# A change to a kernel

A Trainium2 kernel in Tile for eight cores. Each change is traced through the code before it is run; then its result is given, and at the end why.

## The inputs

From the reference program:

~~~python
D_MODEL = 1024
BATCH = 1
SEQ = 256
DEPTH = 2
N_MIXERS = 2
N_POOL_LAYERS = (DEPTH + 1) // 2
N_MOBA_LAYERS = DEPTH // 2
POOL_WINDOWS = (2, 4, 8, 16)
N_POOL_GROUPS = len(POOL_WINDOWS)
POOL_GROUP = D_MODEL // N_POOL_GROUPS
HEAD_DIM = 64
N_HEADS = D_MODEL // HEAD_DIM
MOBA_BLOCK = 256
MOBA_TOPK = 3
Q_CHUNK = 128
NUM_BUCKETS = 32
MAX_DISTANCE = 1024
D_FF = 4 * D_MODEL
EPS = 1e-6
kernel_name = "hybrid_pool_moba_adaln_block"
_drawn_inputs = setup_float32
def setup_float32(seed: int = 0) -> dict:
    key = jax.random.key(0)
    ks = jax.random.split(key, 16)
    f32 = jnp.float32
    D = D_MODEL
    nrm = lambda k, shape, s: jax.random.normal(k, shape, f32) * s
    return {
        "x": nrm(ks[0], (BATCH, SEQ, D), 1.0),
        "c": nrm(ks[1], (BATCH, D), 1.0),
        "rel_bias": nrm(ks[2], (NUM_BUCKETS, N_HEADS), 0.5),
        "w_mod": nrm(ks[3], (DEPTH, D, 6 * D), 0.5 * D ** -0.5),
        "b_mod": nrm(ks[4], (DEPTH, 6 * D), 0.02),
        "norm_mix": 1.0 + nrm(ks[5], (DEPTH, D), 0.02),
        "norm_mlp": 1.0 + nrm(ks[6], (DEPTH, D), 0.02),
        "w_pool": nrm(ks[7], (N_POOL_LAYERS, N_POOL_GROUPS, POOL_GROUP, POOL_GROUP), POOL_GROUP ** -0.5),
        "pool_scale": 1.0 + nrm(ks[8], (N_POOL_LAYERS, D), 0.05),
        "w_qkv": nrm(ks[9], (N_MOBA_LAYERS, D, 3 * D), D ** -0.5),
        "w_o": nrm(ks[10], (N_MOBA_LAYERS, D, D), D ** -0.5),
        "w_up": nrm(ks[11], (DEPTH, D, D_FF), D ** -0.5),
        "w_down": nrm(ks[12], (DEPTH, D_FF, D), D_FF ** -0.5),
        "norm_final": 1.0 + nrm(ks[13], (D,), 0.02),
    }
def setup_float32(seed=0):
    import zlib
    import numpy as np
    out = dict(_drawn_inputs(seed))
    spreads = {}
    factors = {'norm_mix': 8.0,
     'norm_mlp': 4.482,
     'pool_scale': 4.186,
     'norm_final': 7.333,
     'rel_bias': 5.39}
    for name, (base, spread) in spreads.items():
        noise = np.random.default_rng([zlib.crc32(name.encode()), seed]).standard_normal(out[name].shape)
        drawn = base * np.exp(spread * noise) if base else spread * noise
        out[name] = __import__('jax').numpy.asarray(drawn.astype(out[name].dtype))
    for name, factor in factors.items():
        out[name] = (out[name] * factor).astype(out[name].dtype)
    return out
def setup_inputs():
    return {k: jnp.asarray(v).astype(jnp.bfloat16) for k, v in setup_float32(0).items()}
~~~

## The kernel

This version passes the check below. Lines that stand in the diff are not repeated here, as marked.

~~~python
import ml_dtypes
import numpy as np
import concourse.bass as bass
from concourse import mybir
F32 = mybir.dt.float32
BF16 = mybir.dt.bfloat16
ALU = mybir.AluOpType
ACT = mybir.ActivationFunctionType
AX = mybir.AxisListType
P = 128
EPS = 1e-6
NEG = -30000.0
WINDOWS = (2, 4, 8, 16)
BUCKET_STARTS = list(range(16)) + [16, 21, 27, 35, 46, 59, 77, 99, 128, 166, 216]
def input_shard_spec():
    ax = ("core_a", "core_b", "hbm")
    return {
        "x": (None, None, ("core_a", "core_b")),
        "rel_bias": (None, ax),
        "norm_mix": (None, ("core_a", "core_b")),
        "norm_mlp": (None, ax),
        "pool_scale": (None, ax),
        "norm_final": (ax,),
        "w_pool": (None, ("core_a", "core_b"), None, "hbm"),
        "w_o": (None, None, ax),
        "w_up": (None, None, ax),
        "w_down": (None, ax, None),
    }
def _pool_bands():
    out = np.zeros((4, P, 3, P), np.float32)
    for g, w in enumerate(WINDOWS):
        m = np.zeros((256, 256), np.float32)
        for t in range(256):
            lo = max(0, t + 1 - w)
            m[lo : t + 1, t] = 1.0 / (t + 1 - lo)
            m[t, t] -= 1.0
        out[g, :, 0] = m[:P, :P]
        out[g, :, 1] = m[P:, P:]
        out[g, :, 2] = m[:P, P:]
    return out.astype(ml_dtypes.bfloat16)
def _bucket_onehot():
    oh = np.zeros((33, 384), np.float32)
    starts = np.array(BUCKET_STARTS)
    for n in range(384):
        d = 255 - n
        if d < 0:
            oh[32, n] = NEG
        else:
            oh[np.searchsorted(starts, d, side="right") - 1, n] = 1.0
    return oh.astype(ml_dtypes.bfloat16)
def kernel(tc, ins, outs):
    nc = tc.nc
    out = outs[0]
    sp, act, dve, pe, pool_e = nc.sync, nc.scalar, nc.vector, nc.tensor, nc.gpsimd
    act.add_instruction(mybir.InstLoadActFuncSet(name=nc.get_next_instruction_name(), act_func_set_id=6, engine=mybir.EngineType.Activation, ins=[], outs=[]))
    pid, pid_v, pid_t = sp.partition_id(), dve.partition_id(), pe.partition_id()
    bands_d = nc.inline_tensor(_pool_bands().reshape(4 * P, 3 * P), name="pool_bands")
    onehot_d = nc.inline_tensor(_bucket_onehot(), name="bucket_onehot")
    sync_dep = mybir.DependencyInfo(mybir.DependencyClass.Sync, mybir.DependencyReason.DATA)
    with (
        tc.sbuf_pool(name="sb", bufs=1) as sb,
        tc.tile_pool(name="dr", bufs=1, space=bass.MemoryType.DRAM) as dr,
        tc.psum_pool(name="ps_big", bufs=2) as ps_big,
        tc.psum_pool(name="ps_dn", bufs=2) as ps_dn,
        tc.psum_pool(name="ps_s", bufs=3) as ps_s,
        tc.psum_pool(name="ps_w", bufs=1) as ps_w,
        tc.manual_schedule(),
    ):
        def T(name, shape, dt=BF16):
            return sb.tile(shape, dt, name=name)
        big = lambda shape, dt=F32: ps_big.tile(shape, dt, name="big", tag="big")
        small = lambda name, shape, dt=F32: ps_s.tile(shape, dt, name=name, tag="small")
        xp = T("xp", [P, 2, 256])
        wm = {
            "0a": [T(f"wm0a{i}", [P, 4, 256]) for i in range(2)],
            "0b": [T(f"wm0b{i}", [P, 4, 384]) for i in range(2)],
            "1a": [T(f"wm1a{i}", [P, 4, 256]) for i in range(2)],
            "1b": [T(f"wm1b{i}", [P, 4, 512]) for i in range(2)],
        }
        wup = [[T(f"wup{l}_{i}", [P, 8, 256]) for i in range(2)] for l in range(2)]
        wdn = [[T(f"wdn{l}_{i}", [P, 2, 1024]) for i in range(2)] for l in range(2)]
        wqkv = [T(f"wqkv{i}", [P, 8, P]) for i in range(3)]
        wo = T("wo", [P, 8, P])
        wpl = T("wpl", [P, 2, P])
        band = T("band", [P, 3, P])
        crow = T("crow", [P, 8])
        prm = T("prm", [21, P])
        nfb = T("nfb", [P, P])
        oneh = T("oneh", [33, 384])
        rel = T("rel", [33, 2])
# ... lines 91 to 111 stand in the diff
        def load_dn(l, i, *after):
            src = ins["w_down"][l].rearrange("(k p) n -> p k n", p=P)
            gated(sp.dma_start(out=wdn[l][i][:], in_=src[:, 2 * i : 2 * i + 2, :]), *after)
# ... lines 115 to 127 stand in the diff
        pool_e.affine_select(out=aib[:], in_=onesf[:], pattern=[[1, P]], compare_op=ALU.is_equal, fill=0.0, base=-(P - 1), channel_multiplier=1)
# ... lines 129 to 138 stand in the diff
        m_w = {"0a": 2, "0b": 3, "1a": 2, "1b": 4}
        m_s = {k: T(f"mod{k}_s", [P, w], F32) for k, w in m_w.items()}
        m_r = {k: T(f"mod{k}_r", [P, 8, w], F32) for k, w in m_w.items()}
        st_s, st_r = T("st_s", [P, 2], F32), T("st_r", [P, 8, 2], F32)
        hw = [[P, 130], [P, P]]
        h_s = [msg(f"h{i}", hw) for i in range(3)]
        h_r = [rcv(f"h{i}", hw) for i in range(3)]
        q_s = [[T(f"q{i}_s{h}", [1, P], F32) for h in range(2)] for i in range(3)]
        q_r = [[T(f"q{i}_r{h}", [8, P], F32) for h in range(2)] for i in range(3)]
        d_s = [msg(f"d{i}", [[P, 1024]] * 2) for i in range(2)]
        d_r = [rcv(f"d{i}", [[P, P]] * 2) for i in range(2)]
        o_s, o_r = msg("o", [[P, P]] * 2), rcv("o", [[P, P]] * 2)
        f_s, f_r = msg("f", [[P, 65]] * 2, F32), rcv("f", [[P, 65]] * 2, F32)
        all_r = [st_r, *m_r.values(), *[t for r in (*h_r, *q_r, *d_r, o_r, f_r) for t in r]]
        with tc.collective(replica_groups=[list(range(8))], shared_outs=[t[:] for t in all_r], sems=len(all_r)) as cc:
            sems = dict(zip([id(t) for t in all_r], cc.sems))
            incs = {}
            def send(r, s, **pattern):
                pattern = pattern or dict(repeat="R p f -> S p R f")
                incs[id(r)] = cc.remote_dma_broadcast_einops(r[:], s[:], remote_sem=sems[id(r)], **pattern)
            def recv(r):
                cc.wait_inc(sems[id(r)], incs[id(r)], acquire=[r[:]])
            def gather(r, s, **pattern):
                send(r, s, **pattern)
                recv(r)
# ... lines 164 to 169 stand in the diff
            dve.tensor_scalar(e_c[:], e_c[:], 1.0, None, ALU.add)
            dve.reciprocal(e_c[:], e_c[:])
# ... lines 172 to 182 stand in the diff
                for t in range(nt):
                    for k in range(8):
                        pe.matmul(mp[:, t, :], wm[key][k // 4][:, k % 4, t * P : (t + 1) * P], chl[:, k, :], start=k == 0, stop=k == 7)
# ... lines 186 to 225 stand in the diff
            recv(m_r["0a"])
# ... lines 227 to 259 stand in the diff
                pe.matmul(rp[:], onesf[0:8, :], q_r[i][h][:], start=True, stop=True)
# ... lines 261 to 324 stand in the diff
                recv(r)
                y = small("red", [P, P])
# ... lines 327 to 453 stand in the diff
            shift(2, mo1[:, 3:4])
            g2b = T("g2b", [P, P], F32)
# ... lines 456 to 483 stand in the diff
                xj = T(f"xj{h}", [P, P], F32)
                dve.tensor_tensor(x4[:], y[:], g2b[:], ALU.mult)
                dve.tensor_tensor(x4[:], x4[:], x3T[h][:], ALU.add)
                act.activation(xj[:], x4[:], ACT.Square, scale=1.0 / 32, accum_out=f_s[h][:, 64:65])
                dve.tensor_tensor(half(f_s[h][:, 0:64]), x4[:], nfb[:], ALU.mult)
                send(f_r[h], f_s[h])
            for h in range(2):
                recv(f_r[h])
                rs = T(f"rsf{h}", [P, 1], F32)
                dve.tensor_reduce(rs[:], f_r[h][:, :, 64], AX.X, ALU.add)
                rstd_of(rs[:], rs[:])
# ... lines 495 to 500 stand in the diff
~~~

## The check

Each version is built for the chip and then run in the instruction-level simulator with its race detector on. The run must end, and the outputs must be finite and agree with the reference within bounds. A version can fail by a data race, a semaphore race, a deadlock, NaN or inf, wrong values, a read of memory that it has not written, or a refusal by the build. The simulator fills memory that was never written with NaN and refuses most reads of bytes that still belong to an earlier tile. Tile gives a tile its slot at its first write; tiles of one tag take their slots in the order in which the code first writes them, while other ready work may be reordered; a deadlock over slots is found when the kernel is built.

## Change 1, to the kernel above

~~~diff
--- before.py
+++ after.py
@@ -91,21 +91,15 @@
         def gated(load, *after):
             for a in after:
                 tc.add_manual_dep(load.ins, a.ins.name, sync_dep, reason="keeps the DMA queue short for the exchanges")
+        act.dma_start(out=xp[:], in_=ins["x"][0].rearrange("(h p) d -> p h d", p=P))
         act.dma_start(out=crow[:], in_=ins["c"][0].rearrange("(p k) -> p k", p=P))
-        act.dma_start(out=xp[:], in_=ins["x"][0].rearrange("(h p) d -> p h d", p=P))
+        pool_e.dma_start(out=prm[0:4, :], in_=ins["norm_mix"].rearrange("l (b f) -> (l b) f", f=P))
+        pool_e.dma_start(out=prm[4:6, :], in_=ins["norm_mlp"][:, :])
+        pool_e.dma_start(out=prm[6:7, :], in_=ins["pool_scale"][:, :])
         def load_mod(key, l, col, n, *after):
             src = ins["w_mod"][l].rearrange("(p k) n -> p k n", p=P)
             for i in range(2):
                 gated(sp.dma_start(out=wm[key][i][:], in_=src[:, 4 * i : 4 * i + 4, bass.ds(col + pid * n, n)]), *after)
-        load_mod("0a", 0, 1024, 256)
-        act.dma_start(out=prm[0:4, :], in_=ins["norm_mix"].rearrange("l (b f) -> (l b) f", f=P))
-        act.dma_start(out=prm[4:6, :], in_=ins["norm_mlp"][:, :])
-        act.dma_start(out=prm[6:7, :], in_=ins["pool_scale"][:, :])
-        load_mod("0b", 0, 3072, 384)
-        sp.dma_start(out=band[:].rearrange("p a b -> p (a b)"), in_=bands_d[bass.ds((pid // 2) * P, P), :])
-        sp.dma_start(out=prm[7:9, :], in_=ins["b_mod"][0, bass.ds(1024 + (pid // 2) * 256, 256)].rearrange("(b f) -> b f", f=P))
-        sp.dma_start(out=prm[9:21, :], in_=ins["b_mod"].rearrange("l (j d) -> (l j) d", d=1024)[:, bass.ds(pid * P, P)])
-        act.dma_start(out=wpl[:], in_=ins["w_pool"][0, 0].rearrange("(b p) o -> p b o", p=P))
         def load_up(l, i, *after):
             src = ins["w_up"][l].rearrange("(k p) n -> p k n", p=P)
             gated(sp.dma_start(out=wup[l][i][:], in_=src[:, :, 256 * i : 256 * (i + 1)]), *after)
@@ -115,13 +109,21 @@
         def load_qkv(i, *after):
             src = ins["w_qkv"][0].rearrange("(k p) n -> p k n", p=P)
             gated(sp.dma_start(out=wqkv[i][:], in_=src[:, :, bass.ds(i * 1024 + pid * P, P)]), *after)
+        load_mod("0a", 0, 1024, 256)
+        load_mod("0b", 0, 3072, 384)
+        sp.dma_start(out=band[:].rearrange("p a b -> p (a b)"), in_=bands_d[bass.ds((pid // 2) * P, P), :])
+        sp.dma_start(out=prm[7:9, :], in_=ins["b_mod"][0, bass.ds(1024 + (pid // 2) * 256, 256)].rearrange("(b f) -> b f", f=P))
+        sp.dma_start(out=prm[9:21, :], in_=ins["b_mod"].rearrange("l (j d) -> (l j) d", d=1024)[:, bass.ds(pid * P, P)])
+        sp.dma_start(out=wpl[:], in_=ins["w_pool"][0, 0].rearrange("(b p) o -> p b o", p=P))
         load_up(0, 0)
+        sp.dma_start(out=rel[0:32, :], in_=ins["rel_bias"][:, :])
+        sp.dma_start(out=oneh[:], in_=onehot_d[:, :])
         onesf, idf = T("onesf", [P, P], F32), T("idf", [P, P], F32)
         idb, aib = T("idb", [P, P]), T("aib", [P, P])
-        junk = T("junk", [P, 512])
+        junk = T("junk", [P, 256])
         ones1 = T("ones1", [P, 1])
         epsc = T("epsc", [P, 1], F32)
-        hm = T("hm", [P, 2], F32)
+        vz = [T(f"vz{h}", [P, 384]) for h in range(2)]
         dve.memset(junk[:], 0.0)
         pool_e.memset(onesf[:], 1.0)
         pool_e.affine_select(out=idf[:], in_=onesf[:], pattern=[[-1, P]], compare_op=ALU.is_equal, fill=0.0, base=0, channel_multiplier=1)
@@ -129,10 +131,13 @@
         dve.memset(ones1[:], 1.0 / 1024)
         dve.memset(epsc[:], EPS)
         dve.tensor_copy(idb[:], idf[:])
-        warm_ps = ps_w.tile([P, 512], F32, name="warm")
+        dve.memset(rel[32:33, :], 1.0)
+        dve.memset(vz[0][:], 0.0)
+        dve.memset(vz[1][:], 0.0)
+        warm_ps = ps_w.tile([P, 256], F32, name="warm")
         def warm(n):
             for _ in range(n):
-                pe.matmul(warm_ps[:], junk[:, 0:P], junk[:], start=True, stop=True)
+                pe.matmul(warm_ps[:], junk[:, 0:P], junk[:, 0:256], start=True, stop=True)
         msg = lambda n, shapes, dt=BF16: [T(f"{n}_s{h}", sh, dt) for h, sh in enumerate(shapes)]
         rcv = lambda n, shapes, dt=BF16: [T(f"{n}_r{h}", [P, 8, w], dt) for h, (_, w) in enumerate(shapes)]
         half = lambda ap: ap.bitcast(BF16)
@@ -164,6 +169,11 @@
             def rstd_of(dst, ms):
                 act.activation(dst, ms, ACT.Ln, bias=epsc[0 : ms.shape[0]])
                 act.activation(dst, dst, ACT.Exp, scale=-0.5)
+            xsq = [T(f"xsq{h}", [P, 256], F32) for h in range(2)]
+            act.activation(xsq[0][:], xp[:, 0, :], ACT.Square, scale=2048.0**-0.5, accum_out=st_s[:, 0:1])
+            dve.scalar_tensor_tensor(xsq[1][:], xp[:, 1, :], 1.0 / 2048, xp[:, 1, :], ALU.mult, ALU.mult, accum_out=st_s[:, 1:2])
+            send(st_r, st_s)
+            warm(10)
             e_c, ca = T("e_c", [P, 8], F32), T("ca", [P, 8], F32)
             chl = T("chl", [P, 8, 2])
             act.activation(e_c[:], crow[:], ACT.Exp, scale=-1.0)
@@ -172,11 +182,6 @@
             dve.tensor_tensor(ca[:], crow[:], e_c[:], ALU.mult)
             dve.tensor_copy(chl[:, :, 0], ca[:])
             dve.tensor_tensor(chl[:, :, 1], ca[:], chl[:, :, 0], ALU.subtract)
-            xsq = T("xsq", [P, 256], F32)
-            for h in range(2):
-                act.activation(xsq[:], xp[:, h, :], ACT.Square, scale=2048.0**-0.5, accum_out=st_s[:, h : h + 1])
-            send(st_r, st_s)
-            warm(6)
             def modulation(key):
                 nt = m_w[key]
                 mp = small("mp", [P, nt, 2])
@@ -186,40 +191,37 @@
                 done = dve.tensor_reduce(m_s[key][:], mp[:], AX.X, ALU.add)
                 send(m_r[key], m_s[key])
                 return done
+            prm_ps = small("prm_ps", [P, 22], BF16)
+            pe.transpose(prm_ps[:, 0:21], prm[:], idb[0:21, 0:21])
+            xT = [T(f"xT{h}", [P, P], F32) for h in range(2)]
+            xt_ps = []
+            for h in range(2):
+                t = small("xt", [P, P])
+                pe.matmul(t[:], xp[:, h, bass.ds((pid_t % 2) * P, P)], idb[:], start=True, stop=True)
+                xt_ps.append(t)
+            act.copy(xT[0][:], xt_ps[0][:])
             modulation("0a")
             recv(st_r)
             xrs = T("xrs", [P, 2], F32)
             dve.tensor_reduce(xrs[:], st_r[:].rearrange("p r h -> p h r"), AX.X, ALU.add)
             rstd_of(xrs[:], xrs[:])
+            act.copy(xT[1][:], xt_ps[1][:])
             bandn = T("bandn", [P, 3, P])
             for i, h in ((0, 0), (1, 1), (2, 0)):
                 dve.tensor_scalar(bandn[:, i, :], band[:, i, :], xrs[:, h : h + 1], None, ALU.mult)
-            xT = [T(f"xT{h}", [P, P], F32) for h in range(2)]
-            for h in range(2):
-                t = small("xt", [P, P])
-                pe.matmul(t[:], xp[:, h, bass.ds((pid_t % 2) * P, P)], idb[:], start=True, stop=True)
-                act.copy(xT[h][:], t[:])
-            prm_ps = small("prm_ps", [P, 22], BF16)
-            pe.transpose(prm_ps[:, 0:21], prm[:], idb[0:21, 0:21])
             prmT, prm1 = T("prmT", [P, 21], F32), T("prm1", [P, 21], F32)
             dve.tensor_copy(prmT[:], prm_ps[:, 0:21])
             dve.tensor_scalar(prm1[:], prmT[:], 1.0, None, ALU.add)
             z = [T(f"z{h}", [P, 2, P]) for h in range(2)]
-            for h in range(2):
-                z_ps = big([P, 2, P])
-                for b in range(2):
-                    xb = lambda hh: xp[:, hh, b * P : (b + 1) * P]
-                    if h == 0:
-                        pe.matmul(z_ps[:, b, :], xb(0), bandn[:, 0, :], start=True, stop=True)
-                    else:
-                        pe.matmul(z_ps[:, b, :], xb(1), bandn[:, 1, :], start=True, stop=False)
-                        pe.matmul(z_ps[:, b, :], xb(0), bandn[:, 2, :], start=False, stop=True)
-                if h == 0:
-                    act.copy(z[h][:], z_ps[:])
-                else:
-                    dve.tensor_copy(z[h][:], z_ps[:])
-            sent0b = modulation("0b")
-            load_up(0, 1, sent0b)
+            xb = lambda h, b: xp[:, h, b * P : (b + 1) * P]
+            z_ps = [big([P, 2, P]) for _ in range(2)]
+            for b in range(2):
+                pe.matmul(z_ps[0][:, b, :], xb(0, b), bandn[:, 0, :], start=True, stop=True)
+            for b in range(2):
+                pe.matmul(z_ps[1][:, b, :], xb(1, b), bandn[:, 1, :], start=True, stop=False)
+                pe.matmul(z_ps[1][:, b, :], xb(0, b), bandn[:, 2, :], start=False, stop=True)
+            act.copy(z[0][:], z_ps[0][:])
+            dve.tensor_copy(z[1][:], z_ps[1][:])
             vecs = lambda key: m_r[key][:].rearrange("p r t -> p (r t)").rearrange("p (j s) -> p j s", s=8)
             own = lambda key, a, b: vecs(key)[:, a:b, bass.ds(pid_v, 1)].rearrange("p j o -> p (j o)")
             sc = T("scales", [P, 8], F32)
@@ -227,33 +229,44 @@
             wpls = T("wpls", [P, 2, P])
             dve.tensor_tensor(sc[:, 0:2], vecs("0a")[:, 0, bass.ds(2 * (pid_v // 2), 2)], prm1[:, 7:9], ALU.add)
             dve.tensor_tensor(sc[:, 0:2], sc[:, 0:2], prmT[:, 0:2], ALU.mult)
-            for b in range(2):
-                dve.tensor_scalar(wpls[:, b, :], wpl[:, b, :], sc[:, b : b + 1], None, ALU.mult)
+            act.activation(wpls[:, 0, :], wpl[:, 0, :], ACT.Copy, scale=sc[:, 0:1])
+            dve.tensor_scalar(wpls[:, 1, :], wpl[:, 1, :], sc[:, 1:2], None, ALU.mult)
             dve.scalar_tensor_tensor(sc[:, 2:3], own("0a", 1, 2), prmT[:, 11:12], prmT[:, 6:7], ALU.add, ALU.mult)
+            sent0b = modulation("0b")
             def shift(i, col):
                 dve.tensor_copy(h_s[i][0][:, 128:129], col)
                 dve.tensor_tensor(h_s[i][0][:, 129:130], col, h_s[i][0][:, 128:129], ALU.subtract)
             x1 = [T(f"x1_{h}", [P, P], F32) for h in range(2)]
+            sq = [[T(f"sq{i}_{h}", [P, P]) for h in range(2)] for i in range(3)]
             for h in range(2):
                 y = small("y0", [P, P])
                 for b in range(2):
                     pe.matmul(y[:], wpls[:, b, :], z[h][:, b, :], start=b == 0, stop=b == 1)
                 dve.scalar_tensor_tensor(x1[h][:], y[:], sc[:, 2:3], xT[h][:], ALU.mult, ALU.add)
+                act.activation(sq[0][h][:], x1[h][:], ACT.Square)
+            def send_q(i):
+                for h in range(2):
+                    s_ps = small("ssq", [1, P])
+                    pe.matmul(s_ps[:], ones1[:], sq[i][h][:], start=True, stop=True)
+                    act.copy(q_s[i][h][:], s_ps[:])
+                    send(q_r[i][h], q_s[i][h], repeat="R p f -> S (R p) f")
+            send_q(0)
+            warm(4)
             recv(m_r["0b"])
             mo0 = T("mo0", [P, 3], F32)
             dve.tensor_tensor(mo0[:], own("0b", 0, 3), prmT[:, 12:15], ALU.add)
             dve.scalar_tensor_tensor(sc[:, 3:4], mo0[:, 1:2], 1.0, prmT[:, 4:5], ALU.add, ALU.mult)
             shift(0, mo0[:, 0:1])
-            def send_h(i, h, xn, scol):
-                done = act.activation(h_s[i][h][:, 0:P], xn[:], ACT.Copy, scale=scol)
-                send(h_r[i][h], h_s[i][h])
-                sq = T(f"sq{i}_{h}", [P, P])
-                dve.tensor_tensor(sq[:], xn[:], xn[:], ALU.mult)
-                s_ps = small("ssq", [1, P])
-                pe.matmul(s_ps[:], ones1[:], sq[:], start=True, stop=True)
-                dve.tensor_copy(q_s[i][h][:], s_ps[:])
-                send(q_r[i][h], q_s[i][h], repeat="R p f -> S (R p) f")
-                return done
+            dve.tensor_scalar(h_s[0][0][:, 0:P], x1[0][:], sc[:, 3:4], None, ALU.mult)
+            send(h_r[0][0], h_s[0][0])
+            hB = act.activation(h_s[0][1][:], x1[1][:], ACT.Copy, scale=sc[:, 3:4])
+            send(h_r[0][1], h_s[0][1])
+            load_up(0, 1, sent0b)
+            load_dn(0, 0, hB)
+            load_dn(0, 1)
+            load_mod("1a", 1, 0, 256)
+            load_qkv(0)
+            load_qkv(1)
             def rstd_bc(i, h):
                 recv(q_r[i][h])
                 rp = small("rp", [P, P])
@@ -261,64 +274,53 @@
                 bc = T(f"rb{i}_{h}", [P, P], F32)
                 rstd_of(bc[:], rp[:])
                 return bc
-            sent = [send_h(0, h, x1[h], sc[:, 3:4]) for h in range(2)]
-            load_dn(0, 0, sent[1])
-            load_dn(0, 1)
-            load_mod("1a", 1, 0, 256)
-            load_qkv(0)
-            load_qkv(1)
-            act.dma_start(out=rel[0:32, :], in_=ins["rel_bias"][:, :])
-            act.dma_start(out=oneh[:], in_=onehot_d[:, :])
-            nf = ins["norm_final"][:].rearrange("(o d) -> o d", o=1)
-            act.dma_start(out=nfb[:], in_=nf.to_broadcast([P, P]))
-            dve.memset(rel[32:33, :], 1.0)
-            dve.memset(hm[:], 0.0)
-            dve.memset(hm[0:64, 0:1], 0.125)
-            dve.memset(hm[64:128, 1:2], 0.125)
+            vec = small("vec", [2, 384])
+            pe.matmul(vec[:], rel[:], oneh[:], start=True, stop=True)
+            vec_s = T("vec_s", [2, 384])
+            act.copy(vec_s[:], vec[:])
             warm(6)
-            def up_mm(l, i, h):
-                w = 130 if h == 0 else P
-                us = []
+            def up(l, i):
+                bu = T(f"bu{l}", [P, 4], F32)
+                a = [T(f"a{l}_{h}", [P, 4, P]) for h in range(2)]
+                t = [T(f"ut{l}_{h}", [P, 4, P], F32) for h in range(2)]
+                r = [T(f"ur{l}_{h}", [P, 4, P]) for h in range(2)]
+                bc = [None, None]
                 for g in range(2):
-                    u = big([P, 2, w])
-                    for f in range(2):
-                        for k in range(8):
-                            pe.matmul(u[:, f, :], wup[l][g][:, k, f * P : (f + 1) * P], h_r[i][h][:, k, :], start=k == 0, stop=k == 7)
-                    if g == 0:
-                        us.append(rstd_bc(i, h))
-                    us.append(u)
-                return us
-            def up_ev(l, h, us, bu):
-                bc = us[0]
-                a = T(f"a{l}_{h}", [P, 4, P])
-                t = T(f"ut{l}_{h}", [P, 4, P], F32)
-                r = T(f"ur{l}_{h}", [P, 4, P])
-                for g in range(2):
-                    u = us[1 + g]
-                    s = slice(2 * g, 2 * g + 2)
-                    if h == 0:
-                        dve.tensor_reduce(bu[:, s], u[:, :, 128:130], AX.X, ALU.add)
-                    dve.tensor_tensor(t[:, s, :], u[:, :, 0:P], bc[:].unsqueeze(1).to_broadcast([P, 2, P]), ALU.mult)
-                    act.activation(r[:, 2 * g, :], t[:, 2 * g, :], ACT.Relu, bias=bu[:, 2 * g : 2 * g + 1])
-                    dve.tensor_scalar(r[:, 2 * g + 1, :], t[:, 2 * g + 1, :], bu[:, 2 * g + 1 : 2 * g + 2], 0.0, ALU.add, ALU.max)
-                    dve.tensor_tensor(a[:, s, :], r[:, s, :], r[:, s, :], ALU.mult)
+                    for h in range(2):
+                        if g == 0:
+                            recv(h_r[i][h])
+                        u = big([P, 2, 130 if h == 0 else P])
+                        for f in range(2):
+                            for k in range(8):
+                                pe.matmul(u[:, f, :], wup[l][g][:, k, f * P : (f + 1) * P], h_r[i][h][:, k, :], start=k == 0, stop=k == 7)
+                            if g == 0 and f == 0:
+                                bc[h] = rstd_bc(i, h)
+                        s, f0, f1 = slice(2 * g, 2 * g + 2), 2 * g, 2 * g + 1
+                        if h == 0:
+                            dve.tensor_reduce(bu[:, s], u[:, :, 128:130], AX.X, ALU.add)
+                        dve.tensor_tensor(t[h][:, s, :], u[:, :, 0:P], bc[h][:].unsqueeze(1).to_broadcast([P, 2, P]), ALU.mult)
+                        act.activation(r[h][:, f0, :], t[h][:, f0, :], ACT.Relu, bias=bu[:, f0 : f0 + 1])
+                        dve.tensor_scalar(r[h][:, f1, :], t[h][:, f1, :], bu[:, f1 : f1 + 1], 0.0, ALU.add, ALU.max)
+                        dve.tensor_tensor(a[h][:, s, :], r[h][:, s, :], r[h][:, s, :], ALU.mult)
                 return a
-            def down(l, h, a):
-                for q in range(2):
-                    y = ps_dn.tile([P, 512], F32, name="dn", tag="dn")
+            def down(l, h, a, mid=None):
+                for q in range(4):
+                    y = ps_dn.tile([P, 256], F32, name="dn", tag="dn")
                     if l == 0:
-                        for m in range(4):
+                        for m in range(2):
                             for f in range(4):
-                                pe.matmul(y[:, m * P : (m + 1) * P], wdn[0][f // 2][:, f % 2, (4 * q + m) * P : (4 * q + m + 1) * P], a[:, f, :], start=f == 0, stop=f == 3)
+                                c = (2 * q + m) * P
+                                pe.matmul(y[:, m * P : (m + 1) * P], wdn[0][f // 2][:, f % 2, c : c + P], a[h][:, f, :], start=f == 0, stop=f == 3)
                     else:
                         for f in range(4):
-                            pe.matmul(y[:], a[:, f, :], wdn[1][f // 2][:, f % 2, 512 * q : 512 * (q + 1)], start=f == 0, stop=f == 3)
-                    dst = d_s[l][h][:, 512 * q : 512 * (q + 1)]
-                    if q == 0:
-                        act.copy(dst, y[:])
+                            pe.matmul(y[:], a[h][:, f, :], wdn[1][f // 2][:, f % 2, 256 * q : 256 * (q + 1)], start=f == 0, stop=f == 3)
+                    dst = d_s[l][h][:, 256 * q : 256 * (q + 1)]
+                    if q % 2 == 0:
+                        done = act.copy(dst, y[:])
                     else:
-                        act.copy(dst[:, 0:256], y[:, 0:256])
-                        done = dve.tensor_copy(dst[:, 256:512], y[:, 256:512])
+                        dve.tensor_copy(dst, y[:])
+                    if q == 1 and mid is not None:
+                        mid()
                 send(d_r[l][h], d_s[l][h], rearrange="R p (S f) -> S p R f")
                 return done
             def reduce8(r):
@@ -327,127 +329,129 @@
                 for k in range(8):
                     pe.matmul(y[:], idb[:], r[:, k, :], start=k == 0, stop=k == 7)
                 return y
-            bu0 = T("bu0", [P, 4], F32)
-            a0 = []
-            for h in range(2):
-                recv(h_r[0][h])
-                a0.append(up_ev(0, h, up_mm(0, 0, h), bu0))
-            modulation("1a")
-            vec = small("vec", [2, 384])
-            pe.matmul(vec[:], rel[:], oneh[:], start=True, stop=True)
-            dA = down(0, 0, a0[0])
+            a0 = up(0, 0)
+            dA = down(0, 0, a0)
             load_qkv(2, dA)
-            vec_s = T("vec_s", [2, 384])
-            dve.tensor_copy(vec_s[:], vec[:])
             vec_d = dr.tile([2, 384], BF16, name="vec_d")
-            act.dma_start(out=vec_d[:], in_=vec_s[:])
+            sp.dma_start(out=vec_d[:], in_=vec_s[:])
             hank = T("hank", [P, 2, 256])
             va = vec_d[:]
-            act.dma_start(out=hank[:], in_=bass.AP(va.tensor, va.offset, [[1, P], [384, 2], [1, 256]]))
-            down(0, 1, a0[1])
+            sp.dma_start(out=hank[:], in_=bass.AP(va.tensor, va.offset, [[1, P], [384, 2], [1, 256]]))
+            down(0, 1, a0, lambda: modulation("1a"))
+            warm(2)
             recv(m_r["1a"])
             mo1 = T("mo1", [P, 6], F32)
-            dve.tensor_tensor(mo1[:, 0:2], own("1a", 0, 2), prmT[:, 15:17], ALU.add)
             nm1 = T("nm1", [P, 1], F32)
             dve.tensor_copy(nm1[:], prmT[:, 2:4][:, bass.ds(pid_v % 2, 1)])
+            dve.tensor_tensor(mo1[:, 0:2], own("1a", 0, 2), prmT[:, 15:17], ALU.add)
             dve.scalar_tensor_tensor(sc[:, 4:5], mo1[:, 1:2], 1.0, nm1[:], ALU.add, ALU.mult)
             shift(1, mo1[:, 0:1])
-            warm(2)
+            def residual(i, ys, g, x_in, x_out, scol):
+                gs = T(f"gs{i}", [P, 1], F32)
+                dve.tensor_tensor(gs[:], g, scol, ALU.mult)
+                xs = [T(f"xs{i}_{h}", [P, P], F32) for h in range(2)]
+                for h in range(2):
+                    act.activation(xs[h][:], x_in[h][:], ACT.Copy, scale=scol)
+                for h in range(2):
+                    y = ys(h)
+                    done = dve.scalar_tensor_tensor(h_s[i][h][:, 0:P], y[:], gs[:], xs[h][:], ALU.mult, ALU.add)
+                    send(h_r[i][h], h_s[i][h])
+                    dve.scalar_tensor_tensor(x_out[h][:], y[:], g, x_in[h][:], ALU.mult, ALU.add)
+                    act.activation(sq[i][h][:], x_out[h][:], ACT.Square)
+                send_q(i)
+                return done
             x2 = [T(f"x2_{h}", [P, P], F32) for h in range(2)]
-            sent = []
-            for h in range(2):
-                y = reduce8(d_r[0][h])
-                dve.scalar_tensor_tensor(x2[h][:], y[:], mo0[:, 2:3], x1[h][:], ALU.mult, ALU.add)
-                sent.append(send_h(1, h, x2[h], sc[:, 4:5]))
-            load_mod("1b", 1, 2048, 512, sent[1])
-            gated(sp.dma_start(out=wo[:], in_=ins["w_o"][0].rearrange("(p k) n -> p k n", p=P)))
+            hB = residual(1, lambda h: reduce8(d_r[0][h]), mo0[:, 2:3], x1, x2, sc[:, 4:5])
+            load_mod("1b", 1, 2048, 512, hB)
+            sp.dma_start(out=wo[:], in_=ins["w_o"][0].rearrange("(p k) n -> p k n", p=P))
+            nf = ins["norm_final"][:].rearrange("(o d) -> o d", o=1)
+            sp.dma_start(out=nfb[:], in_=nf.to_broadcast([P, P]))
             load_up(1, 0)
-            warm(4)
+            warm(3)
             kT = T("kT", [P, 256])
-            vt = [T(f"vt{h}", [P, P]) for h in range(2)]
             x3 = [T(f"x3_{h}", [P, P], F32) for h in range(2)]
-            bq, hmb = T("bq", [P, 3], F32), T("hmb", [P, 2], F32)
-            qz = [T(f"qz{h}", [P, 2, P]) for h in range(2)]
+            bq = T("bq", [P, 2], F32)
+            qb = [T(f"qb{h}", [P, P]) for h in range(2)]
             cols = T("cols", [P, 2], F32)
-            def qkv_mm(h):
+            s_ps = [None, None]
+            def bias_mm(h):
+                nk = P * (h + 1)
+                s_ps[h] = ps_dn.tile([P, 2, 256], F32, name="dn", tag="dn")
+                pe.matmul(s_ps[h][:, :, 0:nk], aib[:], hank[:, :, 256 - nk : 256], start=True, stop=False)
+            def qkv(h):
                 hr = h_r[1][h]
                 recv(hr)
-                w = 130 if h == 0 else P
-                qk = big([P, 2, w])
-                for j in range(2):
-                    for k in range(8):
-                        pe.matmul(qk[:, j, :], wqkv[j][:, k, :], hr[:, k, :], start=k == 0, stop=k == 7)
-                    if j == 0:
-                        bc = rstd_bc(1, h)
-                        cp = small("cp", [P, 1])
-                        pe.matmul(cp[:], q_r[1][h][:], onesf[0:8, 0:1], start=True, stop=True)
-                        rstd_of(cols[:, h : h + 1], cp[:])
-                v = small("v", [P, P])
+                qp, kp, v = big([P, 130 if h == 0 else P]), big([P, P]), small("v", [P, P])
+                for k in range(8):
+                    pe.matmul(qp[:], wqkv[0][:, k, :], hr[:, k, :], start=k == 0, stop=k == 7)
+                bc = rstd_bc(1, h)
+                cp = small("cp", [P, 1])
+                pe.matmul(cp[:], q_r[1][h][:], onesf[0:8, 0:1], start=True, stop=True)
+                rstd_of(cols[:, h : h + 1], cp[:])
+                for k in range(8):
+                    pe.matmul(kp[:], wqkv[1][:, k, :], hr[:, k, 0:P], start=k == 0, stop=k == 7)
                 for k in range(8):
                     pe.matmul(v[:], hr[:, k, 0:P], wqkv[2][:, k, :], start=k == 0, stop=k == 7)
-                return qk, v, bc
-            def qkv_ev(h, qk, v, bc):
                 if h == 0:
-                    dve.tensor_reduce(bq[:, 0:2], qk[:, :, 128:130], AX.X, ALU.add)
-                    dve.tensor_scalar(hmb[:], hm[:], bq[:, 0:1], None, ALU.mult)
-                qkn = T(f"qkn{h}", [P, 2, P], F32)
-                dve.tensor_tensor(qkn[:], qk[:, :, 0:P], bc[:].unsqueeze(1).to_broadcast([P, 2, P]), ALU.mult)
-                for e in range(2):
-                    act.activation(qz[h][:, e, :], qkn[:, 0, :], ACT.Identity, bias=hmb[:, e : e + 1], scale=hm[:, e : e + 1])
-                dve.tensor_scalar(kT[:, h * P : (h + 1) * P], qkn[:, 1, :], bq[:, 1:2], None, ALU.add)
-                dve.tensor_scalar(vt[h][:], v[:], cols[:, h : h + 1], None, ALU.mult)
+                    dve.tensor_reduce(bq[:, 0:1], qp[:, 128:130], AX.X, ALU.add)
+                    dve.tensor_scalar(bq[:, 0:1], bq[:, 0:1], 0.125, None, ALU.mult)
+                qn = T(f"qn{h}", [P, P], F32)
+                dve.scalar_tensor_tensor(qn[:], qp[:, 0:P], 0.125, bc[:], ALU.mult, ALU.mult)
+                act.activation(qb[h][:], qn[:], ACT.Identity, bias=bq[:, 0:1])
+                dve.tensor_tensor(kT[:, h * P : (h + 1) * P], kp[:], bc[:], ALU.mult)
+                vd = vz[h][:].rearrange("p (e f) -> p e f", e=2)[:, :, 0:64]
+                act.activation(vd, v[:].rearrange("p (e f) -> p e f", e=2), ACT.Copy, scale=cols[:, h : h + 1])
             def scores(h):
                 nk = P * (h + 1)
-                s = ps_dn.tile([P, 2, 256], F32, name="dn", tag="dn")
                 for e in range(2):
-                    pe.matmul(s[:, e, 0:nk], aib[:], hank[:, e, 256 - nk : 256], start=True, stop=False)
-                    pe.matmul(s[:, e, 0:nk], qz[h][:, e, :], kT[:, 0:nk], start=False, stop=True)
-                return s
+                    r = slice(64 * e, 64 * e + 64)
+                    pe.matmul(s_ps[h][:, e, 0:nk], qb[h][r, :], kT[r, 0:nk], start=False, stop=e == 1)
             p = [T(f"p{h}", [P, 2, 256]) for h in range(2)]
             dg = [T(f"dg{h}", [P, 2, P]) for h in range(2)]
             pT = [T(f"pT{h}", [P, 2, 2, P]) for h in range(2)]
-            def softmax(h, s):
+            def softmax(h):
                 nk = P * (h + 1)
                 nm, ls = T(f"nm{h}", [P, 2], F32), T(f"ls{h}", [P, 2], F32)
-                dve.tensor_reduce(nm[:], s[:, :, 0:nk], AX.X, ALU.max, negate=True)
                 for e in range(2):
-                    act.activation(p[h][:, e, 0:nk], s[:, e, 0:nk], ACT.Exp, bias=nm[:, e : e + 1], accum_out=ls[:, e : e + 1])
+                    dve.tensor_reduce(nm[:, e : e + 1], s_ps[h][:, e, 0:nk], AX.X, ALU.max, negate=True)
+                    act.activation(p[h][:, e, 0:nk], s_ps[h][:, e, 0:nk], ACT.Exp, bias=nm[:, e : e + 1], accum_out=ls[:, e : e + 1])
+                for e in range(2):
                     dve.reciprocal(ls[:, e : e + 1], ls[:, e : e + 1])
                     dve.tensor_scalar(dg[h][:, e, :], idb[:], ls[:, e : e + 1], None, ALU.mult)
             def attend(h):
-                pt = big([P, 2, 2, P])
-                o = small("o", [P, 2, P])
+                pt = [big([P, 2, P]) for _ in range(2)]
                 for e in range(2):
                     for j in range(h + 1):
-                        pe.matmul(pt[:, e, j, :], p[h][:, e, j * P : (j + 1) * P], dg[h][:, e, :], start=True, stop=True)
-                    if e == 0:
-                        act.copy(pT[h][:, 0, 0 : h + 1, :], pt[:, 0, 0 : h + 1, :])
-                    else:
-                        dve.tensor_copy(pT[h][:, 1, 0 : h + 1, :], pt[:, 1, 0 : h + 1, :])
+                        pe.matmul(pt[e][:, j, :], p[h][:, e, j * P : (j + 1) * P], dg[h][:, e, :], start=True, stop=True)
+                act.copy(pT[h][:, 0, 0 : h + 1, :], pt[0][:, 0 : h + 1, :])
+                dve.tensor_copy(pT[h][:, 1, 0 : h + 1, :], pt[1][:, 0 : h + 1, :])
+                o = small("o", [P, P])
+                n = 0
                 for e in range(2):
                     for j in range(h + 1):
-                        pe.matmul(o[:, e, :], vt[j][:], pT[h][:, e, j, :], start=j == 0, stop=j == h)
-                act.activation(o_s[h][0:64, :], o[0:64, 0, :], ACT.Identity, bias=bq[0:64, 2:3])
-                done = dve.tensor_scalar(o_s[h][64:128, :], o[64:128, 1, :], bq[64:128, 2:3], None, ALU.add)
+                        pe.matmul(o[:], vz[j][:, e * P : (e + 1) * P], pT[h][:, e, j, :], start=n == 0, stop=n == 2 * h + 1)
+                        n += 1
+                done = dve.tensor_scalar(o_s[h][:], o[:], bq[:, 1:2], None, ALU.add)
                 send(o_r[h], o_s[h], repeat="R (a b) f -> S (R a) b f", sizes={"b": 8})
                 return done
-            A = qkv_mm(0)
+            bias_mm(0)
+            bias_mm(1)
+            qkv(0)
             bv = small("bv", [P, 2])
             for k in range(8):
                 pe.matmul(bv[:], wqkv[2][:, k, :], h_r[1][0][:, k, 128:130], start=k == 0, stop=k == 7)
-            qkv_ev(0, *A)
-            dve.tensor_reduce(bq[:, 2:3], bv[:], AX.X, ALU.add)
-            sA = scores(0)
-            softmax(0, sA)
-            B = qkv_mm(1)
+            dve.tensor_reduce(bq[:, 1:2], bv[:], AX.X, ALU.add)
+            scores(0)
+            softmax(0)
+            qkv(1)
+            scores(1)
             oA = attend(0)
-            qkv_ev(1, *B)
-            sB = scores(1)
-            softmax(1, sB)
+            softmax(1)
             modulation("1b")
             oB = attend(1)
             load_up(1, 1, oA)
             load_dn(1, 0, oB)
+            warm(3)
             recv(m_r["1b"])
             dve.tensor_tensor(mo1[:, 2:6], own("1b", 0, 4), prmT[:, 17:21], ALU.add)
             dve.scalar_tensor_tensor(sc[:, 5:6], mo1[:, 4:5], 1.0, prmT[:, 5:6], ALU.add, ALU.mult)
@@ -456,28 +460,23 @@
             gp = small("g2p", [P, P])
             pe.matmul(gp[:], mo1[:, 5:6].to_broadcast([P, P]), idf[:], start=True, stop=True)
             act.copy(g2b[:], gp[:])
-            sent = []
-            for h in range(2):
+            def project(h):
                 recv(o_r[h])
                 y = small("yo", [P, P])
                 for k in range(8):
                     pe.matmul(y[:], wo[:, k, :], o_r[h][:, k, :], start=k == 0, stop=k == 7)
-                dve.scalar_tensor_tensor(x3[h][:], y[:], mo1[:, 2:3], x2[h][:], ALU.mult, ALU.add)
-                sent.append(send_h(2, h, x3[h], sc[:, 5:6]))
-            load_dn(1, 1, sent[1])
+                return y
+            hB = residual(2, project, mo1[:, 2:3], x2, x3, sc[:, 5:6])
+            load_dn(1, 1, hB)
             x3T = [T(f"x3T{h}", [P, P], F32) for h in range(2)]
             for h in range(2):
                 t = small("x3t", [P, P])
                 pe.transpose(t[:], x3[h][:], idf[:])
                 act.copy(x3T[h][:], t[:])
-            warm(3)
-            bu1 = T("bu1", [P, 4], F32)
-            a1 = []
-            for h in range(2):
-                recv(h_r[2][h])
-                a1.append(up_ev(1, h, up_mm(1, 2, h), bu1))
-            for h in range(2):
-                down(1, h, a1[h])
+            warm(2)
+            a1 = up(1, 2)
+            for h in range(2):
+                down(1, h, a1)
             for h in range(2):
                 y = reduce8(d_r[1][h])
                 x4 = T(f"x4_{h}", [P, P], F32)
@@ -495,6 +494,6 @@
                 ob = T(f"ob{h}", [P, 8, P])
                 orow = out[0, h * P : (h + 1) * P, :].rearrange("p (r f) -> p r f", r=8)
                 dve.tensor_scalar(ob[:, 0:5, :], half(f_r[h][:, 0:5, 0:64]), rs[:], None, ALU.mult)
+                act.activation(ob[:, 5:8, :], half(f_r[h][:, 5:8, 0:64]), ACT.Copy, scale=rs[:])
                 sp.dma_start(out=orow[:, 0:5, :], in_=ob[:, 0:5, :])
-                act.activation(ob[:, 5:8, :], half(f_r[h][:, 5:8, 0:64]), ACT.Copy, scale=rs[:])
-                act.dma_start(out=orow[:, 5:8, :], in_=ob[:, 5:8, :])
+                (sp if h == 0 else act).dma_start(out=orow[:, 5:8, :], in_=ob[:, 5:8, :])
~~~

### Trace

1. The diff in order.
 - Input loads: `xp` and `crow` swap, and `prm[0:7]` moves to `pool_e`. `wpl`, `rel` and `oneh` move to `sp`.
 - Constants: `hm` goes and `vz[0..1]` [P,384] arrives. `junk` and `warm_ps` shrink to 256 columns.
 - Front: the statistics are sent first and `xsq` becomes two tiles. `prm_ps`, `xt`, `xt` (tag "small", 3 slots) move ahead of `modulation("0a")`. Both `z_ps` take the two "big" slots.
 - First layer: `wpls[0]` goes to ACT. `send_h` becomes `send_q` plus separate `h_s` sends.
 - `up` interleaves g and h; `down` uses four 256-column "dn" tiles.
 - `residual` computes `h_s` straight from PSUM.
 - Attention: `hm`/`qz` are replaced by `qb` sliced in rows of 64. `bias_mm` fills `s_ps[h]` early, `vz` replaces `vt`, and the k bias is gone.
 - Tail: `project`, `a1 = up(1, 2)`, and the last output DMA on `sp` or `act`.

2. Small slots at the front. First writes run `prm_ps`, `xt` 0, `xt` 1, then `mp`. With three slots, does `mp` wait on `prm_ps`, whose reader `dve.tensor_copy(prmT[:], prm_ps[:, 0:21])` stands after the `mp` reduction on DVE? `act.copy(xT[0][:], xt_ps[0][:])` stands before `modulation("0a")` and frees one slot. Allocation draws from free slots, so `mp` takes that one. `xt` 1 is freed by `act.copy(xT[1]...)`, which depends on its matmul, with the ACT work ahead of it fed by `st_r`. No cycle.

3. Statistics. ACT sums (x·2048^-0.5)² into column 0, and DVE sums x·x/2048 into column 1. Both columns of `st_s` are written before `send(st_r, st_s)`. The two DVE tensor inputs are the same slice, so their start quadrants agree.

4. Parameter rows. 0:4, 4:6, 6:7, 7:9 and 9:21 cover all 21 rows of `prm`. `rel` rows 0:32 come by DMA and row 32 by `dve.memset(rel[32:33, :], 1.0)`. All 33 rows are written before `vec`, which takes 384·4 = 1536 bytes of one bank.

5. `z_ps` and `up`. Both `z_ps` tiles are written, then copied by ACT and DVE, with no third "big" before that. In `up`, trips (g,h) are (0,0), (0,1), (1,0), (1,1). The third `u` needs the first one's DVE readers, which need `bc[0]`. That comes from `rstd_bc(i, 0)`, inside the first trip. `bu` columns for each g are written at h = 0 before h = 1 uses them. Closed.

6. `down`. q = 0..3 covers columns 0:1024 of `d_s`. For l = 0, c = (2q+m)·128 ends at 896:1024. Each tile holds 1024 bytes per partition. The two "dn" slots alternate between ACT and DVE evacuation. `mid` runs at q = 1 and uses only "small". The `sp` gates follow `sent0b`, `hB`, `dA`, `oA` and `oB`; the weights needed before each gate's producer stand ahead of it on that queue. No cycle shows.

7. `send_q` and `residual`. `sq[i][h]` is written by ACT Square before the `ones1` matmul. With g the gate and s the scale, `h_s` = y·(g·s) + x·s, which equals (x + g·y)·s. `shift` writes columns 128:130 of `h_s[i][0]` before its send. The sends feed the same `h_r` and `q_r` semaphores, one recv each per i and h. Closed.

8. `vz`. Rearranging 384 columns with e = 2 gives runs of 192, so `vd` writes 0:64 and 192:256. Reads are 0:128 and 128:256. Head 0 gets values in output rows 0:64 and zeros above; head 1 gets zeros below and values in 64:128. Both memsets come first. Summing over e and j into one `o` with n = 0 starting the group is right. Softmax rows sum to one, so adding `bq[:, 1:2]` afterwards is right.

9. Dropped k bias. It adds q·b_k to every key of one query, which softmax cancels. `qb` = 0.125·(qp·bc) + 0.125·b_q is the former scaling. The values agree.

10. `s_ps`. Each tile is [P,2,256] F32 = 2048 bytes, one whole bank. `bias_mm(1)` writes 512 columns with K = 128, `start=True`. Then `scores` issues, for e = 0 and 1:
 `r = slice(64 * e, 64 * e + 64)`
 `pe.matmul(s_ps[h][:, e, 0:nk], qb[h][r, :], kT[r, 0:nk], start=False, stop=e == 1)`
 Accumulation arithmetic: the bias start sets the bits of the columns it writes, so both later matmuls add. The values would be right if the two writes were ordered.

11. Are they ordered? For h = 0, e = 0 takes operands from partitions 0:64, so its row position is 0 and it covers 64 rows. e = 1 takes partitions 64:128, row position 64. Both write all 128 output partitions, thus all four quadrants, of the one bank: bytes 0:512 for e = 0 and 1024:1536 for e = 1. For h = 1 the ranges are 0:1024 and 1024:2048 of the other bank. The columns are disjoint, so addresses alone do not conflict.

12. The Trainium skill's PSUM page states that different row tiles cannot access the same PSUM bank at the same time, that nothing in the instruction set prevents this and software must synchronise it. Two such writes in one bank and quadrant raise the collision error at four or more fp32 columns. Here there are 128 or 256 columns.

13. Could the in-order completion of matmuls close it? The TensorE page says matmuls on distinct row groups run concurrently, starting about 4 ns apart, and these stream 128 or 256 columns each. Completion order does not separate the accesses. Could a wait close it? Both instructions are on TensorE, adjacent, with the same sources ready (`qb[h]`, `kT`). Between TensorE instructions only queue order is kept, and that does not suffice across row tiles. No instruction lies between e = 0 and e = 1. The replaced code used `qz[h][:, e, :]` with all 128 rows and masked halves, so its two score matmuls did not form row tiles. The suspicion stands: an unordered pair on one bank, in both `scores(0)` and `scores(1)`.

14. Other narrow matmuls. `onesf[0:8, :]`, `rel[:]` (33 rows), `idb[0:21, 0:21]` and `q_r[1][h]` (8 rows) all start at partition 0, and each writes its own tile. No second pair of different row tiles shares a bank.

15. Softmax reads. DVE reduces e = 1 while ACT may exponentiate e = 0 in the same bank. They are different engines on one tile, which same-bank tracking serialises. `pt` is now two tiles, so ACT and DVE copy from different banks. Closed.

16. Tail. "small" tiles `yo`, `x3t`, `ssq` are each evacuated promptly. In `ob`, DVE writes columns 0:5 and ACT 5:8, each before its DMA. Closed.

17. Forecast: slots, values, written bytes and queue gates hold up. The fault is the two 64-row score matmuls into one `s_ps[h]` bank, met first at `scores(0)`. It follows from the issue pattern on every schedule. What remains uncertain is whether the detector models row-tile collisions. The expected result is a PSUM bank conflict reported as a race.

Verdict before the run: it fails with a data race (chance of passing: 30 in 100).

### Result

The version failed with a data race.

~~~text
concourse.bass_interp.WorkerRaceCondition: Worker process crashed during simulation: 1 (exit code 1), 2 (exit code 1), 3 (exit code 1), 4 (exit code 1), 5 (exit code 1), 6 (exit code 1), 7 (exit code 1), 8 (exit code 1)
Worker 1 raised bass_rust.PsumBankConflict: PSUM bank conflict (core 0): PE WRITE(dn_695) and the earlier PE WRITE(dn_695) both use PSUM bank 2, partitions 0-31, and nothing orders them: the earlier instruction is PE instruction #560 and engine PE is only synchronized with PE instructions through #526. PSUM collision: two Tensor Engine matmuls from different row tiles (stationary operands at SBUF partitions 0 and 64, tiling mode 64x128) write the same PSUM bank quadrant (partitions 0-127 and 0-127) without ordering. The PE array runs different row tiles of one tiling mode concurrently; on trn2 [cut]
Prior Instruction I-754 :  PE Matmult wait:S[DVE_88]>=66 out=[dt.float32@dn_695_set:[[512, 128], [1, 128]]] in=[dt.bfloat16@kT_682_set:[[256, 64], [1, 128]], dt.bfloat16@qb0_686_set:[[128, 64], [1, 128]]] start_tensor_calc=False stop_tensor_calc=False tile_size=(64, 128) tile_position=(0, 0) ldweights=False  layer=timed_kernel
Current Instruction I-755 :  PE Matmult out=[dt.float32@dn_695_set+256:[[512, 128], [1, 128]]] in=[dt.bfloat16@kT_682_set+16384:[[256, 64], [1, 128]], dt.bfloat16@qb0_686_set+8192:[[128, 64], [1, 128]]] start_tensor_calc=False stop_tensor_calc=True tile_size=(64, 128) tile_position=(64, 0) ldweights=False  update:S[PE_88]+=2 layer=timed_kernel
Prior Instruction Traceback:
File "kernel.py", line 444, in kernel
scores(0)
File "kernel.py", line 408, in scores
pe.matmul(s_ps[h][:, e, 0:nk], qb[h][r, :], kT[r, 0:nk], start=False, stop=e == 1)
~~~

## Trying a fix

Steps 10 to 13 found this: I-754 and I-755 are `scores(0)` for e = 0 and 1, stationary `qb0` at partitions 0 and 64, both writing `dn_695`, bank 2. Zero-padding each head's queries to 128 rows removes the row tiles; no spare bank is needed.

~~~diff
--- before.py
+++ after.py
@@ -372,5 +372,7 @@
             x3 = [T(f"x3_{h}", [P, P], F32) for h in range(2)]
             bq = T("bq", [P, 2], F32)
-            qb = [T(f"qb{h}", [P, P]) for h in range(2)]
+            qb = [T(f"qb{h}", [P, 2, P]) for h in range(2)]
+            for h in range(2):
+                dve.memset(qb[h][:], 0.0)
             cols = T("cols", [P, 2], F32)
             s_ps = [None, None]
@@ -398,5 +400,6 @@
                 qn = T(f"qn{h}", [P, P], F32)
                 dve.scalar_tensor_tensor(qn[:], qp[:, 0:P], 0.125, bc[:], ALU.mult, ALU.mult)
-                act.activation(qb[h][:], qn[:], ACT.Identity, bias=bq[:, 0:1])
+                act.activation(qb[h][0:64, 0, :], qn[0:64, :], ACT.Identity, bias=bq[0:64, 0:1])
+                dve.tensor_scalar(qb[h][64:128, 1, :], qn[64:128, :], bq[64:128, 0:1], None, ALU.add)
                 dve.tensor_tensor(kT[:, h * P : (h + 1) * P], kp[:], bc[:], ALU.mult)
                 vd = vz[h][:].rearrange("p (e f) -> p e f", e=2)[:, :, 0:64]
@@ -405,6 +408,5 @@
                 nk = P * (h + 1)
                 for e in range(2):
-                    r = slice(64 * e, 64 * e + 64)
-                    pe.matmul(s_ps[h][:, e, 0:nk], qb[h][r, :], kT[r, 0:nk], start=False, stop=e == 1)
+                    pe.matmul(s_ps[h][:, e, 0:nk], qb[h][:, e, :], kT[:, 0:nk], start=False, stop=e == 1)
             p = [T(f"p{h}", [P, 2, 256]) for h in range(2)]
             dg = [T(f"dg{h}", [P, 2, P]) for h in range(2)]
~~~

Both score matmuls now use all 128 rows, so queue order suffices in `scores(0)` and `scores(1)`. The other head's rows are zero and add nothing; every row of `qb` and `kT` is written first. Cost: 256 more bytes per partition for each `qb`, two memsets and one DVE write per h. No PSUM slot changes. The remaining risk is a later fault in attention or the tail that the early stop hid. Chance of passing: 84 in 100.

The patched version passed the check.

The run confirms that the patched version passes the whole check; it was not run on a chip. The patch cures the fault, since no score matmul is a 64-row tile any more. It gives up the change's 64-row slices and brings back zero-padded queries as in `qz`. The early `bias_mm` and `vz` stay. Its hunks were not tested alone.

## Why change 1 failed

The deciding rule is the one of the Trainium skill's PSUM page: two TensorE writes from different row tiles of one tiling mode may not access one bank and quadrant at the same time, however far apart their columns lie. Queue order does not keep such a pair apart. Before the change, `qz[h][:, e, :]` with zeroed halves used all 128 rows and so protected these lines. The page records the collision as measured on trn2, error 1004 at four or more fp32 columns per matmul; a run of the failing version on a chip would be exposed to it.

The trace in hindsight. The forecast before change 1 was right, and steps 11 to 13 decided it. Step 11's byte ranges recount correctly: for h = 0, 0:512 and 1024:1536; for h = 1, 0:1024 and 1024:2048.

Step 15 holds: the patched version, which keeps both heads in one `s_ps[h]` bank, ran through those reads without a report.

Step 17's doubt, "whether the detector models row-tile collisions", is settled: it does, and it names this pair. The same conflict in `scores(1)` was not reached in the failing run, because the simulation stopped first.

To carry over. When a change slices the contraction rows of matmuls so that adjacent ones of one tiling mode start at different partitions (here 0 and 64), check that their outputs lie in different PSUM banks or quadrants, or that a semaphore wait or an explicit drain orders them; disjoint columns and TensorE queue order do not separate different row tiles of one tiling mode in one bank and quadrant.
